# A change to a kernel

A Trainium2 kernel in raw Bass. Each change is traced through the code before it is run; then its result is given, and at the end why.

## The inputs

From the reference program:

~~~python
D_MODEL = 1024
BATCH = 1
SEQ = 1024
DEPTH = 1
CHUNK = 64
Q_BLOCK = 128
SB_HEADS = 8
SB_HEAD_DIM = 64
SB_WIDTH = SB_HEADS * SB_HEAD_DIM
CA_HEADS = 8
CA_HEAD_DIM = 64
CA_WIDTH = CA_HEADS * CA_HEAD_DIM
CA_LEFT_CHUNKS = 8
CA_BAND = (CA_LEFT_CHUNKS + 1) * CHUNK
CA_PAD = CA_LEFT_CHUNKS * CHUNK
REL_CLIP = 128
N_REL = 2 * REL_CLIP + 1
IN_COLS = 3 * SB_WIDTH + 3 * CA_WIDTH + 2 * D_MODEL
PEER_HEADS = 8
PEER_N_KEYS = 128
PEER_N_EXPERTS = PEER_N_KEYS * PEER_N_KEYS
PEER_QUERY_DIM = 256
PEER_HALF = PEER_QUERY_DIM // 2
PEER_TOPK = 16
PEER_TOKEN_BLOCK = 128
RMS_EPS = 1e-6
NEG_INF = -1e30
kernel_name = "hybrid_stickbreak_chunkattn_peer"
_drawn_inputs = setup_inputs
def setup_inputs(seed: int = 0) -> dict:
    key = jax.random.key(seed)
    ks = jax.random.split(key, 16)
    f32 = jnp.float32
    nrm = lambda k, shape, s: jax.random.normal(k, shape, f32) * s
    return {
        "x": nrm(ks[0], (BATCH, SEQ, D_MODEL), 1.0),
        "norm_mix": 1.0 + nrm(ks[1], (DEPTH, D_MODEL), 0.02),
        "w_in": nrm(ks[2], (DEPTH, D_MODEL, IN_COLS), D_MODEL ** -0.5),
        "w_sb_proj": nrm(ks[3], (DEPTH, SB_WIDTH, D_MODEL), SB_WIDTH ** -0.5),
        "w_ca_proj": nrm(ks[4], (DEPTH, CA_WIDTH, D_MODEL), CA_WIDTH ** -0.5),
        "ca_rel_bias": nrm(ks[5], (DEPTH, CA_HEADS, N_REL), 0.5),
        "w_out": nrm(ks[6], (DEPTH, D_MODEL, D_MODEL), D_MODEL ** -0.5),
        "norm_ffn": 1.0 + nrm(ks[7], (DEPTH, D_MODEL), 0.02),
        "peer_w_query": nrm(ks[8], (DEPTH, D_MODEL, PEER_HEADS * PEER_QUERY_DIM), D_MODEL ** -0.5),
        "peer_sub_keys": nrm(ks[9], (DEPTH, PEER_HEADS, 2, PEER_N_KEYS, PEER_HALF), PEER_HALF ** -0.5),
        "peer_u": nrm(ks[10], (DEPTH, PEER_N_EXPERTS, D_MODEL), D_MODEL ** -0.5),
        "peer_v": nrm(ks[11], (DEPTH, PEER_N_EXPERTS, D_MODEL), 0.5),
        "norm_final": 1.0 + nrm(ks[12], (D_MODEL,), 0.02),
    }
def setup_inputs(seed=0):
    import zlib
    import numpy as np
    out = dict(_drawn_inputs(seed))
    spreads = {}
    factors = {}
    for name, (base, spread) in spreads.items():
        noise = np.random.default_rng([zlib.crc32(name.encode()), seed]).standard_normal(out[name].shape)
        drawn = base * np.exp(spread * noise) if base else spread * noise
        out[name] = __import__('jax').numpy.asarray(drawn.astype(out[name].dtype))
    for name, factor in factors.items():
        out[name] = (out[name] * factor).astype(out[name].dtype)
    return out
~~~

## The kernel

This version passes the check below. Parts that the changes do not touch are left out, as marked.

~~~python
from contextlib import ExitStack
import concourse.bass as bass
from concourse import mybir
ALU = mybir.AluOpType
ACT = mybir.ActivationFunctionType
F32 = mybir.dt.float32
I32 = mybir.dt.int32
U32 = mybir.dt.uint32
AX_X = mybir.AxisListType.X
P = 128
D = 1024
S = 1024
NB = S // P
NC = D // P
HD = 64
HEADS = 8
WIDTH = HEADS * HD
NCT = WIDTH // P
HALF = 512
# ... lines 20 to 22 left out
LOWEST = -3.0e38
# ... lines 24 to 27 left out
PH = 8
NK = 128
NS = 2 * PH
TOPK = 16
NEXP = NK * NK
EXP_AND_LN = 6
NSEL = PH * TOPK
def normalise_and_project(nc, x, norm_mix, w_in, rel_reversed, ident, hT, qkT_dram, v_dram, ext_dram, bias_dram):
    XR = 4
    NW = 3
    with ExitStack() as ctx:
        def sb(name, shape, dt=F32):
            return ctx.enter_context(nc.sbuf_tensor(name, shape, dt))
        def sem(name):
            return ctx.enter_context(nc.semaphore(name))
# ... lines 43 to 55 left out
        turned = ctx.enter_context(nc.psum_tensor("turned", [P, 2, NC, P], F32))
        acc = ctx.enter_context(nc.psum_tensor("proj_acc", [P, 4, HALF], F32))
# ... lines 58 to 155 left out
        def _(pe):
            def turn(i):
                for j in range(XR):
                    pe.wait_ge(x_scaled, XR * i + j + 1)
                    pe.wait_ge(h_set, XR * i + j - 1 if j >= 2 or not isinstance(i, int) else 0)
                    for c in range(NC):
                        mm = nc.tensor.transpose(turned[:, j % 2, c, :], xs[:, j, c * P:(c + 1) * P], ident[:, :])
# ... lines 163 to 166 left out
            for a in range(2):
                for n in range(NW):
                    for u in range(UNITS):
# ... lines 170 to 174 left out
                        for c in range(NC):
# ... lines 176 to 181 left out
                            mm = nc.tensor.matmul(acc[:, u % 4, :], lhs, rhs, start=(c == 0), stop=(c == NC - 1))
                        mm.then_inc(acc_full, 1)
def stick_breaking(nc, qkT_dram, v_dram, neg_suffix, neg_ones, ident, masked, oT_dram):
    LARGE = 30.0
    SLOTS = 6
    AHEAD = 4
    STEPS = [(t, j, max(0, j - 4 * t) * P) for t in range(2) for j in range(4 * t + 3, -1, -1)]
    NSTEP = 2 * len(STEPS)
    step = [(h, *STEPS[i]) for i in range(len(STEPS)) for h in range(2)]
    LAST = [n for n, (h, t, j, c0) in enumerate(step) if j == 0]
    with ExitStack() as ctx:
        def sb(name, shape, dt=F32):
            return ctx.enter_context(nc.sbuf_tensor(name, shape, dt))
        def sem(name):
            return ctx.enter_context(nc.semaphore(name))
# ... lines 197 to 209 left out
        wts_set, wts_used, o_set, o_copied = sem("sb_wts"), sem("sb_wts_used"), sem("sb_o"), sem("sb_copied")
# ... lines 211 to 215 left out
        def _(sp):
            def turn(i):
                for h in range(2):
                    sp.wait_ge(wts_used, NSTEP * i)
                    row = i * P + h * HD
# ... lines 221 to 227 left out
        def _(pool):
            nc.gpsimd.memset(zeros[:, :], 0.0).then_inc(zeros_set, 1)
            pool.wait_ge(zeros_set, 1)
            def turn(i):
                for n, (h, t, j, c0) in enumerate(step):
                    first = j == 4 * t + 3
# ... lines 234 to 257 left out
        def _(pe):
            def scores(i, n):
# ... lines 260 to 264 left out
                mm = nc.tensor.matmul(z[:, n % SLOTS, c0:], qk[:, h, 1, j * P:(j + 1) * P],
                                      qk[:, h, 0, t * HALF + c0:(t + 1) * HALF], start=True, stop=True)
                if diag:
                    mm = nc.tensor.matmul(z[:, n % SLOTS, c0:c0 + P], ident[:, :], masked[:, :], start=False, stop=True,
                                          skip_group_check=True)
                mm.then_inc(z_set, 1)
            def after(i, n):
                h, t, j, c0 = step[n]
                pe.wait_ge(soft_set, NSTEP * i + n + 1)
                mm = nc.tensor.matmul(z[:, n % SLOTS, c0:], neg_suffix[:, :], soft[:, n % SLOTS, c0:],
                                      start=False, stop=True, skip_group_check=True)
                if j < 4 * t + 3:
                    old = max(0, j + 1 - 4 * t) * P
                    pe.wait_ge(total_set, TOTALS * i + adds_before(n - 1))
                    mm = nc.tensor.matmul(z[:, n % SLOTS, old:], neg_ones[:, :], total[:, h, old:],
                                          start=False, stop=True, skip_group_check=True)
                mm.then_inc(after_set, 1)
            def values(i, n):
# ... lines 283 to 286 left out
                mm = nc.tensor.matmul(o[:, h, c0:], v[:, h, j, :], wts[:, n % SLOTS, c0:],
# ... lines 288 to 304 left out
        def _(act):
            def log_part(i, n):
                h, t, j, c0 = step[n]
                act.wait_ge(low_set, NSTEP * i + n + 1)
                s = low[:, n % SLOTS, c0:]
                nc.scalar.activation(s, s, ACT.Exp).then_inc(exp_set, 1)
                act.wait_ge(exp_set, NSTEP * i + n + 1)
                nc.scalar.activation(s, s, ACT.Ln, bias=1.0).then_inc(log_set, 1)
            def weights(i, n):
                h, t, j, c0 = step[n]
# ... lines 315 to 317 left out
                nc.scalar.activation(wts[:, n % SLOTS, c0:], z[:, n % SLOTS, c0:], ACT.Exp).then_inc(wts_set, 1)
# ... lines 319 to 330 left out
        def _(dve):
            def limit(i, n):
                h, t, j, c0 = step[n]
                dve.wait_ge(z_set, NSTEP * i + n + 1)
                nc.vector.tensor_single_scalar(low[:, n % SLOTS, c0:], z[:, n % SLOTS, c0:], LARGE, ALU.min).then_inc(low_set, 1)
            def softplus(i, n):
                h, t, j, c0 = step[n]
# ... lines 338 to 341 left out
            def copy_out(i, k):
                n = LAST[k]
                h, t, j, c0 = step[n]
# ... lines 345 to 364 left out
def chunk_attention(nc, qkT_dram, v_dram, ident, bias_dram, oT_dram):
    SLOTS = 2
    step = [(h, qb, min(qb, 4) + 1) for qb in range(NB) for h in range(2)]
    NSTEP = len(step)
    PAIRS = HEADS // 2
    with ExitStack() as ctx:
        def sb(name, shape, dt=F32):
            return ctx.enter_context(nc.sbuf_tensor(name, shape, dt))
        def sem(name):
            return ctx.enter_context(nc.semaphore(name))
        qk = sb("ca_qk", [HD, 2, 2, S])
        v = sb("ca_v", [P, 2, NB, HD])
# ... lines 377 to 380 left out
        mass = sb("ca_mass", [P, 4])
# ... lines 382 to 384 left out
        turned = ctx.enter_context(nc.psum_tensor("ca_turned", [P, 2 * HALF], F32))
# ... lines 386 to 393 left out
        def _(sp):
            def turn(i):
                for h in range(2):
                    sp.wait_ge(o_set, NSTEP * i)
                    row = i * P + h * HD
                    for n in range(2):
                        sp.dma_start(qk[:, h, n, :], qkT_dram[1, n, bass.ds(row, HD), :]).then_inc(head_in[h], 16)
                    sp.dma_start(v[:, h, :, :], v_dram[1, :, bass.ds(row, HD)].rearrange("(b p) d -> p b d", p=P)).then_inc(head_in[h], 16)
# ... lines 402 to 407 left out
        def _(pool):
# ... lines 409 to 412 left out
            def turn(i):
                for n in range(NSTEP):
                    h, qb, nk = step[n]
                    pool.wait_ge(inv_set, NSTEP * i + n + 1)
                    row = prob[:, n % 4, 0:nk * P]
                    nc.gpsimd.tensor_tensor(row, row, inv[:, n % 4:n % 4 + 1].to_broadcast([P, nk * P]), ALU.mult).then_inc(prob_set, 1)
# ... lines 419 to 428 left out
        def _(pe):
            def scores(i, n):
                h, qb, nk = step[n]
# ... lines 432 to 435 left out
                for a in range(0, w, HALF):
                    b = min(w, a + HALF)
                    mm = nc.tensor.matmul(s[:, n % SLOTS, a:b], qk[:, h, 0, qb * P:(qb + 1) * P], qk[:, h, 1, k0 + a:k0 + b],
                                          start=True, stop=True)
                mm.then_inc(s_set, 1)
            def transpose_probs(i, n):
                h, qb, nk = step[n]
                pe.wait_ge(prob_set, NSTEP * i + n + 1)
                pe.wait_ge(probT_set, NSTEP * i + n)
                for b in range(nk):
                    mm = nc.tensor.transpose(turned[:, b * P:(b + 1) * P], prob[:, n % 4, b * P:(b + 1) * P], ident[:, :])
                mm.then_inc(turned_set, 1)
            def values(i, n):
                h, qb, nk = step[n]
# ... lines 450 to 452 left out
                for b in range(nk):
                    mm = nc.tensor.matmul(o[:, h, (qb % 4) * P:(qb % 4 + 1) * P], v[:, h, qb - nk + 1 + b, :], probT[:, n % 2, b, :],
                                          start=(b == 0), stop=(b == nk - 1))
                mm.then_inc(o_set, 1)
            def turn(i):
                for n in range(NSTEP + 3):
                    if n < NSTEP:
                        scores(i, n)
# ... lines 461 to 468 left out
        def _(act):
            def turn(i):
                for n in range(NSTEP + 1):
                    if n < NSTEP:
                        h, qb, nk = step[n]
                        act.wait_ge(neg_set, NSTEP * i + n + 1)
                        nc.scalar.activation(prob[:, n % 4, 0:nk * P], prob[:, n % 4, 0:nk * P], ACT.Exp, bias=neg_top[:, n % 4:n % 4 + 1],
                                             accum_out=mass[:, n % 4:n % 4 + 1]).then_inc(exp_set, 1)
                    if n >= 1:
                        m = n - 1
                        h, qb, nk = step[m]
# ... lines 480 to 487 left out
        def _(dve):
            def biased(i, n):
                h, qb, nk = step[n]
# ... lines 491 to 494 left out
                row = prob[:, n % 4, 0:nk * P]
                nc.vector.tensor_tensor(row, s[:, n % SLOTS, 0:nk * P], bias[:, h, BAND - nk * P:], ALU.add).then_inc(biased_set, 1)
                dve.wait_ge(biased_set, NSTEP * i + n + 1)
                nc.vector.tensor_reduce(neg_top[:, n % 4:n % 4 + 1], row, AX_X, ALU.max, negate=True).then_inc(neg_set, 1)
            def scaled(i, n):
                h, qb, nk = step[n]
                dve.wait_ge(exp_set, NSTEP * i + n + 1)
                nc.vector.reciprocal(inv[:, n % 4:n % 4 + 1], mass[:, n % 4:n % 4 + 1]).then_inc(inv_set, 1)
# ... lines 503 to 521 left out
def gate_and_merge(nc, w_in, w_sb_proj, w_ca_proj, hT, oT_dram, mT_dram):
    GATES = 6 * WIDTH
    with ExitStack() as ctx:
        def sb(name, shape, dt=F32):
            return ctx.enter_context(nc.sbuf_tensor(name, shape, dt))
        def sem(name):
            return ctx.enter_context(nc.semaphore(name))
        oT = sb("oT", [P, 2, NCT, S])
        wg = sb("w_gate", [P, 2, 2, NC, P])
        wp = sb("w_branch", [P, 2, 2, NCT, P])
        gate = sb("gate", [P, 2, 2, HALF])
        part = sb("part", [P, 2, 2, HALF])
        merged = sb("merged", [P, 2, HALF])
        acc = ctx.enter_context(nc.psum_tensor("merge_acc", [P, 2, 4, HALF], F32))
# ... lines 536 to 538 left out
        gate_set, part_set, merged_set = sem("gate_set"), sem("part_set"), sem("merged_set")
        stored = [sem("merge_stored0"), sem("merge_stored1")]
        PAIRS = NC // 2
# ... lines 542 to 546 left out
        def _(sp):
            def turn(i):
                for j in range(2):
                    if not isinstance(i, int):
# ... lines 551 to 560 left out
        def _(pool):
# ... lines 562 to 571 left out
            for u in range(2):
                pool.wait_ge(stored[u], 16 * NC)
        @block.tensor
        def _(pe):
            def turn(i):
                for j in range(2):
                    pe.wait_ge(w_loaded[j], 64 * i + 64)
                    for u in range(2):
                        cols = slice(u * HALF, (u + 1) * HALF)
                        n = 2 * j + u
                        pe.wait_ge(merged_set, 4 * i + n - 1 if n >= 2 else 4 * i)
                        for a in range(2):
                            for c in range(NC):
                                mm = nc.tensor.matmul(acc[:, u, a, :], wg[:, j, a, c, :], hT[:, c, cols], start=(c == 0), stop=(c == NC - 1))
                        mm.then_inc(gates_full, 1)
                        pe.wait_ge(o_in, 32)
                        for a in range(2):
                            for c in range(NCT):
                                mm = nc.tensor.matmul(acc[:, u, 2 + a, :], wp[:, j, a, c, :], oT[:, a, c, cols], start=(c == 0), stop=(c == NCT - 1))
                        mm.then_inc(branches_full, 1)
# ... lines 592 to 595 left out
        def _(act):
            def turn(i):
                for n in range(4):
# ... lines 599 to 601 left out
                    nc.scalar.activation(gate[:, u, :, :], acc[:, u, 0:2, :], ACT.Sigmoid).then_inc(gate_set, 1)
# ... lines 603 to 606 left out
        def _(dve):
            def turn(i):
                for n in range(4):
                    u = n % 2
                    dve.wait_ge(gate_set, 4 * i + n + 1)
                    dve.wait_ge(branches_full, 4 * i + n + 1)
                    dve.wait_ge(merged_set, 4 * i + n - 1 if n >= 2 else 4 * i)
                    nc.vector.tensor_tensor(part[:, u, :, :], gate[:, u, :, :], acc[:, u, 2:4, :], ALU.mult).then_inc(part_set, 1)
                    dve.wait_ge(part_set, 4 * i + n + 1)
                    dve.wait_ge(stored[u], 16 * (2 * i + n // 2))
                    nc.vector.tensor_tensor(merged[:, u, :], part[:, u, 0, :], part[:, u, 1, :], ALU.add).then_inc(merged_set, 1)
            turn(0)
            with dve.Fori(1, PAIRS) as i:
                turn(i)
def route_and_retrieve(nc, x, w_out, norm_ffn, w_query, keysT, expert_u, expert_v, norm_final, ident, mT_dram, out):
# ... lines 622 to 628 stand in the diff
        def sem(name):
            return ctx.enter_context(nc.semaphore(name))
        wo = sb("w_out_sb", [P, NC, D])
        wq = sb("w_query_sb", [P, NC, QG * HALF])
        keys = sb("keys", [P, NS, NK])
        g2 = sb("g2", [P, D])
        gf = sb("gf", [P, D])
        u_rows = sb("u_rows", [P, RU, D])
        v_rows = sb("v_rows", [P, RV, D])
        x1n, x1c = sb("x1_next", [P, D]), sb("x1_now", [P, D])
        h2n, h2c = sb("h2_next", [P, D]), sb("h2_now", [P, D])
        q = sb("query", [P, NS * NK])
        qT = sb("queryT", [P, NS, NK])
# ... lines 642 to 648 stand in the diff
        hot = scores2[:, :, :].rearrange("p a (b i) -> p (a b) i", i=TOPK)
        diag = sb("diag", [P, RV, P])
        tv = sb("top_values", [P, NS, TOPK])
        ti = sb("top_index", [P, NS, TOPK], U32)
        bv = sb("best_values", [P, PH, TOPK])
        bp = sb("best_pos", [P, PH, TOPK], U32)
        bij = sb("best_ij", [P, 2, NSEL], U32)
        eij = sb("expert_ij", [P, 2, NSEL])
        iota = sb("iota", [P, TOPK])
        shifted = sb("shifted", [P, PH, TOPK])
        mass = sb("gate_mass", [P, PH])
        minv = sb("gate_inv", [P, PH])
        gate_n, gate_c = sb("gate_next", [P, NSEL]), sb("gate_now", [P, NSEL])
        idx_n, idx_c = sb("index_next", [P, NSEL], I32), sb("index_now", [P, NSEL], I32)
        dots = sb("dots", [P, NSEL])
        gel = sb("gelu", [P, NSEL])
        wts = sb("expert_wts", [P, NSEL])
        eps = sb("eps2", [P, 1])
        ss, root, rstd = sb("ss2", [P, 1]), sb("root2", [P, 1]), sb("rstd2", [P, 1])
        ssy, rooty, rstdy = sb("ssy", [P, 1]), sb("rooty", [P, 1]), sb("rstdy", [P, 1])
        front = ctx.enter_context(nc.psum_tensor("front", [P, 4, HALF], F32))
        sums = ctx.enter_context(nc.psum_tensor("sums", [P, 2, HALF], F32))
        wo_in = [sem("wo_in0"), sem("wo_in1")]
        g2_in, keys_in, gf_in, eps_set, iota_set = sem("g2_in"), sem("keys_in"), sem("gf_in"), sem("eps2_set"), sem("iota_set")
        m_in, x_in = sem("m_in"), sem("xb_in")
        wq_in = [sem(f"wq_in{i}") for i in range(QG)]
        unit_full, unit_taken = sem("unit_full"), sem("unit_taken")
# ... lines 676 to 682 stand in the diff
        v_free, y_set, ysq_set, yroot_set, yrstd_set, yout_set = (sem("v_free"), sem("y_set"), sem("ysq_set"), sem("yroot_set"),
                                                                  sem("yrstd_set"), sem("yout_set"))
        y_stored, search_passed, pool_passed = sem("y_stored"), sem("search_passed"), sem("pool_passed")
        x_rows = x.rearrange("a (b p) d -> (a b) p d", p=P)
        out_rows = out.rearrange("a (b p) d -> (a b) p d", p=P)
        wq_rows = w_query[0].rearrange("(c p) n -> p c n", p=P)
        def unit(u, b):
            bank = front[:, u % 4, :]
            if u < 2:
                if u == 0:
                    nc.tensor.wait_ge(m_in, 16 * b + 16)
                nc.tensor.wait_ge(unit_taken, 14 * b)
                nc.tensor.wait_ge(wo_in[u], 16)
                for c in range(NC):
                    mm = nc.tensor.matmul(bank, mblk[:, c, :], wo[:, c, u * HALF:(u + 1) * HALF], start=(c == 0), stop=(c == NC - 1))
            elif u < 4:
                nc.tensor.wait_ge(h2_set, b + 1)
# ... lines 700 to 739 stand in the diff
        def search_x1(b, u):
            nc.vector.wait_ge(unit_full, 16 * b + u + 1)
            nc.vector.wait_ge(x_in, 16 * b + 16)
            cols = slice(u * HALF, (u + 1) * HALF)
            nc.vector.tensor_tensor(x1n[:, cols], front[:, u, :], x1n[:, cols], ALU.add).then_inc(x1_set, 1)
        def search_h2(b):
            nc.vector.wait_ge(root_set, b + 1)
# ... lines 747 to 835 stand in the diff
            if s in (UNIT_AT[0] + 2, UNIT_AT[1] + 2):
# ... lines 837 to 866 stand in the diff
                if a == 0:
                    search_block(0)
            sp.dma_start(g2[:, :], norm_ffn.to_broadcast([P, D])).then_inc(g2_in, 16)
            for g in range(QG):
                sp.dma_start(wq[:, :, g * HALF:(g + 1) * HALF], wq_rows[:, :, g * HALF:(g + 1) * HALF]).then_inc(wq_in[g], 16)
            sp.dma_start(keys[:, :, :], keysT).then_inc(keys_in, 16)
            sp.dma_start(gf[:, :], norm_final.rearrange("(a d) -> a d", a=1).to_broadcast([P, D])).then_inc(gf_in, 16)
            with sp.Fori(1, NB) as b:
                search_block(b)
        @block.gpsimd
        def _(pool):
            nc.gpsimd.iota(iota[:, :], [[1, TOPK]], base=0, channel_multiplier=0,
                           allow_small_or_imprecise_dtypes=True).then_inc(iota_set, 1)
            def gather_u(index, col, n, b):
                if b is not None:
                    pool.wait_ge(dot_set, SLOTS * b + n - RU + 1)
                    pool.sem_inc(pool_passed, 1)
                elif n >= RU:
                    pool.wait_ge(dot_set, n - RU + 1)
                pool.indirect_dma_start(u_rows[:, n % RU, :], None, expert_u[0], bass.IndirectOffsetOnAxis(index[:, col:col + 1], 0)).then_inc(u_in[n % RU], 16)
            def gather_v(n, b):
                pool.wait_ge(v_free, SLOTS * b + n + 1)
# ... lines 889 to 908 stand in the diff
            for n in range(TOPK):
                gather_u(idx_n, n, n, None)
            retrieve(0, False)
            with pool.Fori(1, NB - 1) as b:
                retrieve(b, False)
            retrieve(NB - 1, True)
        @block.tensor
        def _(pe):
            pe.sem_inc(v_free, RV)
            for u in range(16):
                unit(u, 0)
            def retrieve(b, last):
                for s in range(SLOTS):
# ... lines 922 to 924 left out
                    pe.wait_ge(v_in[s % RV], 16 * (SLOTS // RV) * b + 16 * (s // RV + 1))
                    for a in range(2):
                        mm = nc.tensor.matmul(sums[:, a, :], diag[:, s % RV, :], v_rows[:, s % RV, a * HALF:(a + 1) * HALF],
                                              start=(s == 0), stop=(s == SLOTS - 1))
                    mm.then_inc(v_free, 1)
                    if not last and unit_at(s) is not None:
                        unit(unit_at(s), b + 1)
            retrieve(0, False)
            with pe.Fori(1, NB - 1) as b:
                retrieve(b, False)
            retrieve(NB - 1, True)
# ... lines 936 to 950 stand in the diff
                act.wait_ge(yout_set, b + 1)
                act.dma_start(out_rows[bass.ds(b, 1)][0] if not isinstance(b, int) else out_rows[b], x1c[:, :]).then_inc(y_stored, 16)
            def retrieve(b, last):
                for s in range(SLOTS):
                    if s % TOPK == 0:
                        act.wait_ge(wts_set, PH * b + s // TOPK + 1)
                    act.wait_ge(v_free, SLOTS * b + s + 1)
# ... lines 958 to 966 stand in the diff
                retrieve(b, False)
            retrieve(NB - 1, True)
            act.wait_ge(y_stored, 16 * NB)
        @block.vector
        def _(dve):
# ... lines 972 to 979 stand in the diff
                nc.vector.tensor_tensor_reduce(row, row, h2, 1.0, 0.0, ALU.mult, ALU.add,
                                               dots[:, n % SLOTS:n % SLOTS + 1]).then_inc(dot_set, 1)
            def weigh(h, gate, b):
                dve.wait_ge(gel_set, PH * b + h + 1)
                hs = slice((h % PH) * TOPK, (h % PH) * TOPK + TOPK)
                if h:
                    dve.wait_ge(diag_set, SLOTS * b + TOPK * (h - PH + 1) if h >= PH else SLOTS * b)
                nc.vector.tensor_tensor(wts[:, hs], gel[:, hs], gate[:, hs], ALU.mult).then_inc(wts_set, 1)
# ... lines 988 to 997 stand in the diff
                    n = s + TOPK
                    if n < SLOTS:
# ... lines 1000 to 1014 stand in the diff
                nc.vector.reciprocal(rstdy[:, :], rooty[:, :]).then_inc(yrstd_set, 1)
# ... lines 1016 to 1023 stand in the diff
            with dve.Fori(1, NB - 1) as b:
                retrieve(b, False)
            retrieve(NB - 1, True)
def constants(nc, ident, neg_suffix, neg_ones, masked):
    with ExitStack() as ctx:
        filled = ctx.enter_context(nc.semaphore("filled"))
        block = ctx.enter_context(nc.Block())
        @block.gpsimd
        def _(pool):
            nc.gpsimd.memset(ident[:, :], 0.0).then_inc(filled, 1)
# ... lines 1034 to 1037 left out
            nc.gpsimd.affine_select(out=ident[:, :], in_=ident[:, :], compare_op=ALU.not_equal, fill=1.0,
# ... lines 1039 to 1043 left out
def program(nc, x, norm_mix, w_in, w_sb_proj, w_ca_proj, rel_reversed, w_out, norm_ffn, w_query, keysT,
# ... lines 1045 to 1053 left out
    with ExitStack() as ctx:
        ident, neg_suffix, neg_ones, masked = (ctx.enter_context(nc.sbuf_tensor(n, [P, P], F32))
                                               for n in ("ident", "neg_suffix", "neg_ones", "masked"))
        constants(nc, ident, neg_suffix, neg_ones, masked)
        with nc.sbuf_tensor("hT", [P, NC, S], F32) as hT:
            normalise_and_project(nc, x, norm_mix, w_in, rel_reversed, ident, hT, qkT_dram, v_dram, ext_dram, bias_dram)
            stick_breaking(nc, qkT_dram, v_dram, neg_suffix, neg_ones, ident, masked, oT_dram)
            chunk_attention(nc, qkT_dram, v_dram, ident, bias_dram, oT_dram)
            gate_and_merge(nc, w_in, w_sb_proj, w_ca_proj, hT, oT_dram, mT_dram)
        route_and_retrieve(nc, x, w_out, norm_ffn, w_query, keysT, expert_u, expert_v, norm_final, ident, mT_dram, out)
_INS = ["x", "norm_mix", "w_in", "w_sb_proj", "w_ca_proj", "ca_rel_bias", "w_out", "norm_ffn", "peer_w_query",
        "peer_sub_keys", "peer_u", "peer_v", "norm_final"]
def kernel(**inputs):
# ... lines 1067 to 1071 left out
    for name in _INS:
# ... lines 1073 to 1075 left out
        if name == "peer_sub_keys":
            a = a[0].transpose(3, 0, 1, 2).reshape(P, NS, NK)
# ... lines 1078 to 1083 left out
~~~

## The check

Each version is built for the chip and then run in the instruction-level simulator with its race detector on. The run must end, and the outputs must be finite and agree with the reference within bounds. A version can fail by a data race, a semaphore race, a deadlock, NaN or inf, wrong values, a read of memory that it has not written, or a refusal by the build. The simulator fills memory that was never written with NaN and refuses most reads of bytes that still belong to an earlier tile.

## Change 1, to the kernel above

~~~diff
--- before.py
+++ after.py
@@ -622,7 +622,10 @@
     RU = 4
     RV = 4
     SLOTS = NSEL
-    QG = PH * 2 * NK // HALF
+    QG = NS * NK // HALF
+    GH = PH // QG
+    GL = NS // QG
+    GE = GH * TOPK
     with ExitStack() as ctx:
         def sb(name, shape, dt=F32):
             return ctx.enter_context(nc.sbuf_tensor(name, shape, dt))
@@ -642,7 +645,7 @@
         scores = sb("scores", [P, NS, NK])
         scores2 = sb("scores2", [P, NS, NK])
         mblk = q[:, 0:D].rearrange("p (c t) -> p c t", t=P)
-        h2T = qT[:, 0:NC, :]
+        h2T = scores2[:, NS - NC:, :]
         junk = scores2[:, 0:NC, :].rearrange("p a n -> p (a n)")
         cand = q[:, :].rearrange("p (h n) -> p h n", h=PH)
         cand2 = qT[:, :, :].rearrange("p (h a) n -> p h (a n)", a=2)
@@ -676,7 +679,7 @@
         x1_set, sq_set, root_set, rstd_set, h2_set = sem("x1_set"), sem("sq2_set"), sem("root2_set"), sem("rstd2_set"), sem("h2_set")
         search = sem("search")
         shift_set, gexp_set, gate_set = sem("shift_set"), sem("gexp_set"), sem("gate_n_set")
-        idx_set, idx_moved, now_set = sem("idx_set"), sem("idx_moved"), sem("now_set")
+        idx_set, idx_moved, gate_moved, now_set = sem("idx_set"), sem("idx_moved"), sem("gate_moved"), sem("now_set")
         u_in = [sem(f"u_in{i}") for i in range(RU)]
         v_in = [sem(f"v_in{i}") for i in range(RV)]
         dot_set, gel_set, wts_set, diag_set = sem("dot_set"), sem("gel_set"), sem("expert_wts_set"), sem("diag_set")
@@ -700,40 +703,38 @@
                 for c in range(4):
                     k = 4 * (u - 2) + c
                     mm = nc.tensor.transpose(bank[:, c * P:(c + 1) * P], h2n[:, k * P:(k + 1) * P], ident[:, :])
-            elif u < 8:
-                nc.tensor.wait_ge(unit_taken, 14 * b + 2)
-                g = u - 4
+            elif (u - 4) % 3 == 0:
+                nc.tensor.wait_ge(unit_taken, 14 * b + max(2, u - 5))
+                g = (u - 4) // 3
                 nc.tensor.wait_ge(wq_in[g], 16)
                 for c in range(NC):
                     mm = nc.tensor.matmul(bank, h2T[:, c, :], wq[:, c, g * HALF:(g + 1) * HALF], start=(c == 0), stop=(c == NC - 1))
-            elif u < 12:
-                nc.tensor.wait_ge(unit_taken, 14 * b + 2 + (u - 8) + 1)
-                for c in range(4):
-                    k = 4 * (u - 8) + c
-                    mm = nc.tensor.transpose(bank[:, c * P:(c + 1) * P], q[:, k * P:(k + 1) * P], ident[:, :])
             else:
-                nc.tensor.wait_ge(unit_taken, 14 * b + 6 + (u - 12) + 1)
-                nc.tensor.wait_ge(keys_in, 16)
-                for c in range(4):
-                    k = 4 * (u - 12) + c
-                    mm = nc.tensor.matmul(bank[:, c * P:(c + 1) * P], qT[:, k, :], keys[:, k, :], start=True, stop=True)
+                nc.tensor.wait_ge(unit_taken, 14 * b + u - 2)
+                for c in range(GL):
+                    k = GL * ((u - 4) // 3) + c
+                    if (u - 4) % 3 == 1:
+                        mm = nc.tensor.transpose(bank[:, c * P:(c + 1) * P], q[:, k * P:(k + 1) * P], ident[:, :])
+                    else:
+                        nc.tensor.wait_ge(keys_in, 16)
+                        mm = nc.tensor.matmul(bank[:, c * P:(c + 1) * P], qT[:, k, :], keys[:, k, :], start=True, stop=True)
             mm.then_inc(unit_full, 1)
         def take(u, b):
             nc.scalar.wait_ge(unit_full, 16 * b + u + 1)
-            if u < 8:
-                nc.scalar.wait_ge(idx_set, b)
+            nc.scalar.wait_ge(idx_set, QG * b)
+            g = (u - 4) // 3
             if u < 4:
                 dst = h2T[:, 4 * (u - 2):4 * (u - 1), :]
-            elif u < 8:
-                dst = q[:, (u - 4) * HALF:(u - 3) * HALF]
-            elif u < 12:
-                dst = qT[:, 4 * (u - 8):4 * (u - 7), :]
+            elif (u - 4) % 3 == 0:
+                dst = q[:, g * HALF:(g + 1) * HALF]
+            elif (u - 4) % 3 == 1:
+                dst = qT[:, GL * g:GL * (g + 1), :]
             else:
-                dst = scores[:, 4 * (u - 12):4 * (u - 11), :]
+                dst = scores[:, GL * g:GL * (g + 1), :]
             nc.scalar.activation(dst, front[:, u % 4, :], ACT.Copy).then_inc(unit_taken, 1)
         def search_norm_act(b):
             nc.scalar.wait_ge(x1_set, 2 * b + 2)
-            nc.scalar.wait_ge(idx_set, b)
+            nc.scalar.wait_ge(idx_set, QG * b - 2 if not isinstance(b, int) or b else 0)
             nc.scalar.activation(junk, x1n[:, :], ACT.Square, accum_out=ss[:, :]).then_inc(sq_set, 1)
             nc.scalar.wait_ge(sq_set, b + 1)
             nc.scalar.activation(root[:, :], ss[:, :], ACT.Sqrt, scale=1.0 / D, bias=eps[:, 0:1]).then_inc(root_set, 1)
@@ -747,89 +748,91 @@
             nc.vector.reciprocal(rstd[:, :], root[:, :]).then_inc(rstd_set, 1)
             nc.vector.wait_ge(rstd_set, b + 1)
             nc.vector.scalar_tensor_tensor(h2n[:, :], x1n[:, :], rstd[:, 0:1], g2[:, :], op0=ALU.mult, op1=ALU.mult).then_inc(h2_set, 1)
-        LISTS, SUMS, PICK = 5 * NS, 5 * NS + 1, 5 * NS + 1 + 5 * PH
+        LISTS, SUMS, PICK = 5 * GL, 5 * GL + 1, 5 * GL + 1 + 5 * GH
         NSEARCH = PICK + 10
-        def after_step(b, n):
-            nc.vector.wait_ge(search, NSEARCH * b + n)
-            nc.vector.sem_inc(search_passed, 1)
-        def search_lists(b, r):
-            rnd = r // 4
-            if r == 0:
-                nc.vector.wait_ge(unit_taken, 14 * b + 14)
-            if r % 4 == 0:
-                after_step(b, rnd * NS)
-            for l in range(4 * (r % 4), 4 * (r % 4) + 4):
-                if rnd == 0:
-                    step = nc.vector.max(tv[:, l, 0:8], scores[:, l, :])
-                elif rnd == 1:
-                    step = nc.vector.max_index(ti[:, l, 0:8], tv[:, l, 0:8], scores[:, l, :])
-                elif rnd == 2:
-                    step = nc.vector.match_replace(scores2[:, l, :], tv[:, l, 0:8], scores[:, l, :], LOWEST)
-                elif rnd == 3:
-                    step = nc.vector.max(tv[:, l, 8:16], scores2[:, l, :])
+        PIECES = 20
+        def search_piece(b, g, piece):
+            def after_step(n):
+                nc.vector.wait_ge(search, QG * NSEARCH * b + NSEARCH * g + n)
+                nc.vector.sem_inc(search_passed, 1)
+            lists, heads, experts = slice(GL * g, GL * g + GL), slice(GH * g, GH * g + GH), slice(GE * g, GE * g + GE)
+            if piece < 5:
+                if piece == 0:
+                    nc.vector.wait_ge(unit_taken, 14 * b + 5 + 3 * g)
+                if piece == 2:
+                    nc.vector.wait_ge(unit_full, 16 * b + 14)
+                if piece or g or not isinstance(b, int) or b:
+                    after_step(piece * GL)
+                for l in range(GL * g, GL * g + GL):
+                    if piece == 0:
+                        step = nc.vector.max(tv[:, l, 0:8], scores[:, l, :])
+                    elif piece == 1:
+                        step = nc.vector.max_index(ti[:, l, 0:8], tv[:, l, 0:8], scores[:, l, :])
+                    elif piece == 2:
+                        step = nc.vector.match_replace(scores2[:, l, :], tv[:, l, 0:8], scores[:, l, :], LOWEST)
+                    elif piece == 3:
+                        step = nc.vector.max(tv[:, l, 8:16], scores2[:, l, :])
+                    else:
+                        step = nc.vector.max_index(ti[:, l, 8:16], tv[:, l, 8:16], scores2[:, l, :])
+                    step.then_inc(search, 1)
+            elif piece == 5:
+                after_step(LISTS)
+                first = tv[:, lists, :][:, 0::2, :].unsqueeze(3).to_broadcast([P, GH, TOPK, TOPK])
+                second = tv[:, lists, :][:, 1::2, :].unsqueeze(2).to_broadcast([P, GH, TOPK, TOPK])
+                nc.vector.tensor_tensor(cand[:, heads, :].rearrange("p h (i j) -> p h i j", j=TOPK), first, second, ALU.add).then_inc(search, 1)
+            elif piece < 11:
+                rnd = piece - 6
+                after_step(SUMS + rnd * GH)
+                for h in range(GH * g, GH * g + GH):
+                    if rnd == 0:
+                        step = nc.vector.max(bv[:, h, 0:8], cand[:, h, :])
+                    elif rnd == 1:
+                        step = nc.vector.max_index(bp[:, h, 0:8], bv[:, h, 0:8], cand[:, h, :])
+                    elif rnd == 2:
+                        step = nc.vector.match_replace(cand2[:, h, :], bv[:, h, 0:8], cand[:, h, :], LOWEST)
+                    elif rnd == 3:
+                        step = nc.vector.max(bv[:, h, 8:16], cand2[:, h, :])
+                    else:
+                        step = nc.vector.max_index(bp[:, h, 8:16], bv[:, h, 8:16], cand2[:, h, :])
+                    step.then_inc(search, 1)
+            elif piece == 11:
+                after_step(PICK)
+                flat = bp[:, heads, :].rearrange("p h k -> p (h k)")
+                nc.vector.tensor_single_scalar(bij[:, 0, experts], flat, 4, ALU.logical_shift_right).then_inc(search, 1)
+                nc.vector.tensor_single_scalar(bij[:, 1, experts], flat, TOPK - 1, ALU.bitwise_and).then_inc(search, 1)
+                nc.vector.tensor_tensor(shifted[:, heads, :], bv[:, heads, :], bv[:, heads, 0:1].to_broadcast([P, GH, TOPK]), ALU.subtract).then_inc(shift_set, 1)
+            elif piece < 18:
+                side, part = (piece - 12) // 3, (piece - 12) % 3
+                after_step(PICK + 2 + piece - 12)
+                rows = hot[:, experts, :]
+                if part == 0:
+                    pos = bij[:, side, experts].unsqueeze(2).to_broadcast([P, GE, TOPK])
+                    nc.vector.tensor_tensor(rows, pos, iota[:, :].unsqueeze(1).to_broadcast([P, GE, TOPK]), ALU.is_equal).then_inc(search, 1)
+                elif part == 1:
+                    rows4 = rows.rearrange("p (h k) i -> p h k i", h=GH)
+                    key = ti[:, lists, :][:, side::2, :].unsqueeze(2).to_broadcast([P, GH, TOPK, TOPK])
+                    nc.vector.tensor_tensor(rows4, rows4, key, ALU.mult).then_inc(search, 1)
                 else:
-                    step = nc.vector.max_index(ti[:, l, 8:16], tv[:, l, 8:16], scores2[:, l, :])
-                step.then_inc(search, 1)
-        def search_sums(b):
-            after_step(b, LISTS)
-            first = tv[:, 0::2, :].unsqueeze(3).to_broadcast([P, PH, TOPK, TOPK])
-            second = tv[:, 1::2, :].unsqueeze(2).to_broadcast([P, PH, TOPK, TOPK])
-            nc.vector.tensor_tensor(cand.rearrange("p h (i j) -> p h i j", j=TOPK), first, second, ALU.add).then_inc(search, 1)
-        def search_best(b, r):
-            rnd = r // 2
-            if r % 2 == 0:
-                after_step(b, SUMS + rnd * PH)
-            for h in range(4 * (r % 2), 4 * (r % 2) + 4):
-                if rnd == 0:
-                    step = nc.vector.max(bv[:, h, 0:8], cand[:, h, :])
-                elif rnd == 1:
-                    step = nc.vector.max_index(bp[:, h, 0:8], bv[:, h, 0:8], cand[:, h, :])
-                elif rnd == 2:
-                    step = nc.vector.match_replace(cand2[:, h, :], bv[:, h, 0:8], cand[:, h, :], LOWEST)
-                elif rnd == 3:
-                    step = nc.vector.max(bv[:, h, 8:16], cand2[:, h, :])
-                else:
-                    step = nc.vector.max_index(bp[:, h, 8:16], bv[:, h, 8:16], cand2[:, h, :])
-                step.then_inc(search, 1)
-        def search_pick(b, r):
-            flat = bp[:, :, :].rearrange("p h k -> p (h k)")
-            if r == 0:
-                after_step(b, PICK)
-                nc.vector.tensor_single_scalar(bij[:, 0, :], flat, 4, ALU.logical_shift_right).then_inc(search, 1)
-                nc.vector.tensor_single_scalar(bij[:, 1, :], flat, TOPK - 1, ALU.bitwise_and).then_inc(search, 1)
-                after_step(b, PICK + 2)
-                nc.vector.tensor_tensor(shifted[:, :, :], bv[:, :, :], bv[:, :, 0:1].to_broadcast([P, PH, TOPK]), ALU.subtract).then_inc(shift_set, 1)
-            elif r < 7:
-                side, part = (r - 1) // 3, (r - 1) % 3
-                after_step(b, PICK + 2 + r - 1)
-                if part == 0:
-                    pos = bij[:, side, :].unsqueeze(2).to_broadcast([P, NSEL, TOPK])
-                    row = iota[:, :].unsqueeze(1).to_broadcast([P, NSEL, TOPK])
-                    nc.vector.tensor_tensor(hot, pos, row, ALU.is_equal).then_inc(search, 1)
-                elif part == 1:
-                    hot4 = hot.rearrange("p (h k) i -> p h k i", h=PH)
-                    key = ti[:, side::2, :].unsqueeze(2).to_broadcast([P, PH, TOPK, TOPK])
-                    nc.vector.tensor_tensor(hot4, hot4, key, ALU.mult).then_inc(search, 1)
-                else:
-                    nc.vector.tensor_reduce(eij[:, side, :], hot, AX_X, ALU.add).then_inc(search, 1)
-            elif r == 7:
-                after_step(b, PICK + 8)
-                nc.vector.wait_ge(idx_moved, b)
-                nc.vector.scalar_tensor_tensor(idx_n[:, :], eij[:, 0, :], float(NK), eij[:, 1, :], op0=ALU.mult, op1=ALU.add).then_inc(idx_set, 1)
-                nc.vector.wait_ge(gexp_set, b + 1)
-                nc.vector.tensor_reduce(mass[:, :], shifted[:, :, :], AX_X, ALU.add).then_inc(search, 1)
-                after_step(b, PICK + 9)
-                nc.vector.reciprocal(minv[:, :], mass[:, :]).then_inc(search, 1)
+                    nc.vector.tensor_reduce(eij[:, side, experts], rows, AX_X, ALU.add).then_inc(search, 1)
+            elif piece == 18:
+                after_step(PICK + 8)
+                nc.vector.wait_ge(idx_moved, QG * (b - 1) + g + 1 if not isinstance(b, int) or b else 0)
+                nc.vector.scalar_tensor_tensor(idx_n[:, experts], eij[:, 0, experts], float(NK), eij[:, 1, experts],
+                                               op0=ALU.mult, op1=ALU.add).then_inc(idx_set, 1)
+                nc.vector.wait_ge(gexp_set, QG * b + g + 1)
+                nc.vector.tensor_reduce(mass[:, heads], shifted[:, heads, :], AX_X, ALU.add).then_inc(search, 1)
+                after_step(PICK + 9)
+                nc.vector.reciprocal(minv[:, heads], mass[:, heads]).then_inc(search, 1)
             else:
-                after_step(b, PICK + 10)
-                nc.vector.tensor_tensor(gate_n[:, :].rearrange("p (h k) -> p h k", h=PH), shifted[:, :, :],
-                                        minv[:, :].unsqueeze(2).to_broadcast([P, PH, TOPK]), ALU.mult).then_inc(gate_set, 1)
-        def search_exp(b):
-            nc.scalar.wait_ge(shift_set, b + 1)
-            nc.scalar.activation(shifted[:, :, :], shifted[:, :, :], ACT.Exp).then_inc(gexp_set, 1)
-        UNIT_AT = [4, 12, 20, 22, 24, 32, 40, 48, 54, 56, 58, 60, 62, 64, 66, 68]
-        LISTS_AT, SUMS_AT = 71, 91
-        BEST_AT, PICK_AT = 92, 102
+                after_step(PICK + 10)
+                nc.vector.tensor_tensor(gate_n[:, experts].rearrange("p (h k) -> p h k", h=GH), shifted[:, heads, :],
+                                        minv[:, heads].unsqueeze(2).to_broadcast([P, GH, TOPK]), ALU.mult).then_inc(gate_set, 1)
+        def search_exp(b, g):
+            heads = slice(GH * g, GH * g + GH)
+            nc.scalar.wait_ge(shift_set, QG * b + g + 1)
+            nc.scalar.activation(shifted[:, heads, :], shifted[:, heads, :], ACT.Exp).then_inc(gexp_set, 1)
+        UNIT_AT = [4, 12, 20, 22, 24, 30, 32, 36, 42, 44, 48, 54, 56, 60, 66, 68]
+        GROUP_AT = [34, 55, 76, 97]
         def unit_at(s):
             return UNIT_AT.index(s) if s in UNIT_AT else None
         def search_dve(s, b):
@@ -837,30 +840,34 @@
                 search_x1(b, 0 if s < UNIT_AT[1] else 1)
             if s == UNIT_AT[1] + 3:
                 search_h2(b)
-            if LISTS_AT <= s < SUMS_AT:
-                search_lists(b, s - LISTS_AT)
-            if s == SUMS_AT:
-                search_sums(b)
-            if BEST_AT <= s < PICK_AT:
-                search_best(b, s - BEST_AT)
-            if PICK_AT <= s < PICK_AT + 9:
-                search_pick(b, s - PICK_AT)
+            for g in range(QG):
+                if GROUP_AT[g] <= s < GROUP_AT[g] + PIECES:
+                    search_piece(b, g, s - GROUP_AT[g])
         def search_act(s, b):
             if s == UNIT_AT[1] + 2:
                 search_norm_act(b)
-            u = unit_at(s - 2) if s >= 2 else None
+            u = unit_at(s - 1) if s else None
             if u is not None and u >= 2:
                 take(u, b)
-            if s == PICK_AT + 2:
-                search_exp(b)
+            for g in range(QG):
+                if s == GROUP_AT[g] + 14:
+                    search_exp(b, g)
+        def late_dve(s):
+            for k in (2 * s, 2 * s + 1):
+                if k < 2 * PIECES:
+                    search_piece(0, 2 + k // PIECES, k % PIECES)
+        def late_act(s):
+            for g in range(2):
+                if s == (g * PIECES + 12) // 2:
+                    search_exp(0, 2 + g)
         block = ctx.enter_context(nc.Block())
         @block.sync
         def _(sp):
             def search_block(b):
                 sp.wait_ge(unit_full, 16 * b)
-                sp.wait_ge(idx_set, b)
+                sp.wait_ge(idx_set, QG * b - 2 if not isinstance(b, int) else 0)
                 sp.dma_start(mblk, mT_dram.rearrange("(c p) t -> p c t", p=P)[:, :, bass.ds(b * P, P)]).then_inc(m_in, 16)
-                sp.wait_ge(now_set, 3 * b)
+                sp.wait_ge(now_set, 2 * b)
                 sp.dma_start(x1n[:, :], x_rows[bass.ds(b, 1)][0]).then_inc(x_in, 16)
             for a in range(2):
                 sp.dma_start(wo[:, :, a * HALF:(a + 1) * HALF], w_out[0].rearrange("(c p) n -> p c n", p=P)[:, :, a * HALF:(a + 1) * HALF]).then_inc(wo_in[a], 16)
@@ -889,20 +896,27 @@
                 pool.sem_inc(pool_passed, 1)
                 pool.indirect_dma_start(v_rows[:, n % RV, :], None, expert_v[0], bass.IndirectOffsetOnAxis(idx_c[:, n:n + 1], 0)).then_inc(v_in[n % RV], 16)
             def retrieve(b, last):
-                for n in range(RU):
-                    pool.wait_ge(u_in[n], 16 * (SLOTS // RU) * b + 16 * (TOPK // RU))
-                for n in range(RV):
-                    pool.wait_ge(v_in[n], 16 * (SLOTS // RV) * b)
-                pool.wait_ge(idx_set, b + 1)
-                pool.sem_inc(pool_passed, 1)
-                nc.gpsimd.tensor_copy(idx_c[:, :], idx_n[:, :]).then_inc(idx_moved, 1)
-                pool.wait_ge(idx_moved, b + 1)
+                def move_indices(g):
+                    if not isinstance(b, int) or b:
+                        for n in range(RU):
+                            pool.wait_ge(u_in[n], 16 * (SLOTS // RU) * (b - 1) + 16 * (GE // RU) * (g + 1))
+                        for n in range(RV):
+                            pool.wait_ge(v_in[n], 16 * (SLOTS // RV) * (b - 1) + 16 * (GE // RV) * (g + 1))
+                    pool.wait_ge(idx_set, QG * b + g + 1)
+                    pool.sem_inc(pool_passed, 1)
+                    experts = slice(GE * g, GE * g + GE)
+                    nc.gpsimd.tensor_copy(idx_c[:, experts], idx_n[:, experts]).then_inc(idx_moved, 1)
+                    pool.wait_ge(idx_moved, QG * b + g + 1)
+                    pool.sem_inc(pool_passed, 1)
                 for s in range(SLOTS):
+                    for g in range(QG):
+                        if s == max(0, GE * g - TOPK):
+                            move_indices(g)
                     if s + TOPK < SLOTS:
                         gather_u(idx_c, s + TOPK, s + TOPK, b)
                     elif not last:
                         if s + TOPK == SLOTS:
-                            pool.wait_ge(idx_set, b + 2)
+                            pool.wait_ge(idx_set, QG * (b + 1) + 1)
                         gather_u(idx_n, s + TOPK - SLOTS, s + TOPK, b)
                     gather_v(s, b)
             pool.wait_ge(idx_set, 1)
@@ -936,15 +950,18 @@
         @block.scalar
         def _(act):
             act.wait_ge(eps_set, 1)
-            for s in range(SLOTS):
-                search_act(s, 0)
+            search_norm_act(0)
+            for u in range(2, 16):
+                take(u, 0)
+                if u == 9:
+                    search_exp(0, 0)
             def gelu(h, b):
                 act.wait_ge(dot_set, SLOTS * b + TOPK * h + TOPK)
                 hs = slice((h % PH) * TOPK, (h % PH) * TOPK + TOPK)
                 nc.scalar.activation(gel[:, hs], dots[:, hs], ACT.Gelu).then_inc(gel_set, 1)
             def finish(b):
                 act.wait_ge(y_set, b + 1)
-                act.wait_ge(idx_set, min(b + 2, NB) if isinstance(b, int) else b + 2)
+                act.wait_ge(idx_set, min(QG * (b + 2), QG * NB) if isinstance(b, int) else QG * (b + 2))
                 nc.scalar.activation(junk, x1c[:, :], ACT.Square, accum_out=ssy[:, :]).then_inc(ysq_set, 1)
                 act.wait_ge(ysq_set, b + 1)
                 nc.scalar.activation(rooty[:, :], ssy[:, :], ACT.Sqrt, scale=1.0 / D, bias=eps[:, 0:1]).then_inc(yroot_set, 1)
@@ -958,9 +975,12 @@
                     nc.scalar.activation(diag[:, s % RV, :], ident[:, :], ACT.Copy, scale=wts[:, s:s + 1]).then_inc(diag_set, 1)
                     if s % TOPK == TOPK - 1 and not (last and s == SLOTS - 1):
                         gelu(s // TOPK + 1, b)
+                    if isinstance(b, int) and b == 0:
+                        late_act(s)
                     if not last:
                         search_act(s, b + 1)
                 finish(b)
+            search_exp(0, 1)
             gelu(0, 0)
             retrieve(0, False)
             with act.Fori(1, NB - 1) as b:
@@ -972,8 +992,11 @@
             nc.vector.memset(eps[:, :], EPS).then_inc(eps_set, 1)
             dve.wait_ge(g2_in, 16)
             dve.wait_ge(iota_set, 1)
-            for s in range(SLOTS):
-                search_dve(s, 0)
+            for u in range(2):
+                search_x1(0, u)
+            search_h2(0)
+            for piece in range(PIECES):
+                search_piece(0, 0, piece)
             def dot(n, h2, b):
                 row = u_rows[:, n % RU, :]
                 dve.wait_ge(u_in[n % RU], 16 * (SLOTS // RU) * b + 16 * (n // RU + 1))
@@ -988,10 +1011,14 @@
             def retrieve(b, last):
                 dve.wait_ge(dot_set, SLOTS * b + TOPK)
                 nc.vector.tensor_copy(h2c[:, :], h2n[:, :]).then_inc(now_set, 1)
-                dve.wait_ge(wts_set, PH * b + 1)
-                nc.vector.tensor_copy(gate_c[:, :], gate_n[:, :]).then_inc(now_set, 1)
-                dve.wait_ge(now_set, 3 * b + 2)
+                dve.wait_ge(now_set, 2 * b + 1)
                 for s in range(SLOTS):
+                    for g in range(QG):
+                        if s == max(0, GE * g - 2):
+                            dve.wait_ge(wts_set, PH * b + 2 * g + 1)
+                            dve.wait_ge(gate_set, QG * b + g + 1)
+                            experts = slice(GE * g, GE * g + GE)
+                            nc.vector.tensor_copy(gate_c[:, experts], gate_n[:, experts]).then_inc(gate_moved, 1)
                     if s == 1:
                         dve.wait_ge(y_stored, 16 * b)
                         nc.vector.tensor_copy(x1c[:, :], x1n[:, :]).then_inc(now_set, 1)
@@ -1000,15 +1027,18 @@
                         dot(n, h2c[:, :], b)
                     elif not last:
                         dot(n, h2n[:, :], b)
+                    if isinstance(b, int) and b == 0:
+                        late_dve(s)
                     if not last:
                         search_dve(s, b + 1)
                     if n % TOPK == TOPK - 1:
                         if n < SLOTS:
+                            dve.wait_ge(gate_moved, QG * b + n // GE + 1)
                             weigh(n // TOPK, gate_c, b)
                         elif not last:
-                            dve.wait_ge(gate_set, b + 2)
+                            dve.wait_ge(gate_set, QG * (b + 1) + 1)
                             weigh(n // TOPK, gate_n, b)
-                dve.wait_ge(now_set, 3 * b + 3)
+                dve.wait_ge(now_set, 2 * b + 2)
                 dve.wait_ge(v_free, SLOTS * b + SLOTS + RV)
                 nc.vector.tensor_tensor(x1c[:, :], sums[:, :, :].rearrange("p a n -> p (a n)"), x1c[:, :], ALU.add).then_inc(y_set, 1)
                 dve.wait_ge(yroot_set, b + 1)
@@ -1016,8 +1046,10 @@
                 dve.wait_ge(yrstd_set, b + 1)
                 dve.wait_ge(gf_in, 16)
                 nc.vector.scalar_tensor_tensor(x1c[:, :], x1c[:, :], rstdy[:, 0:1], gf[:, :], op0=ALU.mult, op1=ALU.mult).then_inc(yout_set, 1)
-            for n in range(TOPK):
-                dot(n, h2n[:, :], 0)
+            for piece in range(PIECES):
+                if piece < TOPK:
+                    dot(piece, h2n[:, :], 0)
+                search_piece(0, 1, piece)
             dve.wait_ge(gate_set, 1)
             weigh(0, gate_n, 0)
             retrieve(0, False)
~~~

### Trace

1. Hunks in order.
- Constants: QG = 16·128/512 = 4, GH = 2, GL = 4, GE = 32.
- h2T moves from qT to `scores2[:, 8:, :]`. junk stays on scores2[0:8], and mblk is still q[:, 0:1024].
- New semaphore gate_moved.
- `unit`: for u ≥ 4, kinds now cycle by (u-4)%3 as projection, transpose, key scores, with new unit_taken waits over four PSUM banks of front.
- `take`: destinations regrouped, and every take waits `idx_set, QG * b`.
- search_norm_act: idx_set wait becomes QG·b-2.
- Search split into 20 pieces per group of 2 heads; new UNIT_AT and GROUP_AT; late_dve and late_act for block 0.
- sync: waits on idx_set and now_set rescaled.
- gpsimd: idx_c moved in four parts.
- scalar: block 0 prologue is norm, takes 2..15 with an exp after u = 9; finish rescaled.
- vector: prologue runs x1, h2, then group 0's 20 pieces, then dots mixed with group 1; gate_c moved in four parts.

2. Views by group. Does a group touch another group's bytes? hot rows 32g..32g+31 of 16 elements are scores2 lists 4g..4g+3. cand heads 2g, 2g+1 are q columns 512g..512g+511. cand2 for the same heads is qT slots 4g..4g+3. These are disjoint per group. The two overlaps are with h2T (groups 2 and 3 of scores2) and with junk and mblk (groups 0 and 1).

3. PE waits for block 0. Takes exist only for u ≥ 2, so unit_taken after take(u) is u-1.
- unit 4: waits 2 (takes 2, 3), giving h2T complete; bank 0's earlier reader, search_x1(0), precedes h2_set, which unit 2 awaited.
- unit 5: waits 3 = take(4), q group 0. unit 6: waits 4 = take(5), qT.
- unit 7: waits max(2, 2) = 2; bank 3 was emptied by take(3).
- unit 8: 6 = take(7). unit 9: 7 = take(8).
- unit 10: 5 = take(6), bank 2. unit 11: `14 * b + u - 2` = 9 = take(10).
- unit 12: 10 = take(11). unit 13: max(2, 8) = 8 = take(9), bank 1. unit 14: 12 = take(13). unit 15: 13.
Each bank and each source is covered by the right count, so the data side of this table holds.

4. h2T against match_replace. Piece 2 of groups 2 and 3 writes scores2[8:16], which units 4, 7, 10 and 13 read. The closing line is `nc.vector.wait_ge(unit_full, 16 * b + 14)`: the fourteenth increment is unit 13's. Note that the condition is only `piece == 2`, so it applies to group 0 as well.

5. Can the block 0 prologue meet that wait? The three queues, in program order:
- PE: `for u in range(16): unit(u, 0)`, where unit u ends with `mm.then_inc(unit_full, 1)`.
- ACT: `search_norm_act(0)`, takes 2..9, then `if u == 9: search_exp(0, 0)`, then take(10).
- DVE: search_x1 twice, search_h2, then `for piece in range(PIECES): search_piece(0, 0, piece)`.
ACT: after take(9), unit_taken = 8. search_exp(0, 0) waits `shift_set, QG * b + g + 1` = 1. The only increment of shift_set is in piece 11.
DVE: piece 0 waits unit_taken ≥ 5, met by take(6). Piece 1 waits search ≥ 4, met. Piece 2 waits unit_full ≥ 14. Piece 11 stands behind piece 2 on the same queue.
PE: units 0..9 complete, so unit_full = 10. Unit 10 waits 5, met, so unit_full = 11. Unit 11 waits unit_taken ≥ 9, but the value is 8.

6. Could something else raise either count? unit_taken is incremented only by take's `activation(...).then_inc(unit_taken, 1)`; the x1 reads increment x1_set. unit_full is incremented once per unit. PE reaches unit 13 only after units 11 and 12 in its own stream, and unit 12 needs take(11) too. Unit 13's own requirement of 8 would be met, but it is queued behind unit 11. take(10) sits behind the exp on ACT.
The cycle is: unit 11 waits for take(10); take(10) follows search_exp(0, 0); that waits for piece 11; piece 11 follows piece 2; piece 2 waits for unit 13; unit 13 follows unit 11. No schedule breaks it, since every link is an in-order wait.

7. Steady state, for contrast: in retrieve, take(10, b+1) falls at s = 49 and take(13) at 55, while group 0's exp is at 34+14 = 48. DVE piece 2 of group 0 is at s = 36 and waits for unit 13, which PE issues at s = 54. DVE stalled at s = 36 supplies dots only to n = 52, and ACT needs wts_set from the weigh for expert group 3 at s = 48, which DVE issues at n = 63, s = 47. So PE could not reach s = 54 either. That would be a second cycle, later than the first.

8. Anything that would fail before the prologue stalls? The earlier four functions are unchanged. Junk writes scores2[0:8] before any piece; sq_set is awaited by ACT before the takes. mblk in q[:, 0:1024] is read by units 0 and 1, and take(4) writes q only after unit_full 5. The sync queue's search_block(0) waits zero values. Pool waits `idx_set, 1` and issues nothing onto shared rows. No race is seen in this stretch.

9. Build side: the new slices keep partition dim 0 at 128. The widest new patterns ([P, 2, 16, 16]) have the same rank as the old [P, 8, 16, 16] ones. h2T is an SBUF view, legal as stationary operand and ACT output. No buffer is added, and one semaphore is. The late indices (late_dve k up to 39, so s up to 19) and the partial index moves are never reached.

10. Weighing: the hang of steps 5 and 6 is certain and comes in the first block, with unit_taken at 8, unit_full at 11 and shift_set at 0. Nothing earlier on the printed lines produces a race or a bad value. The forecast is a deadlock among PE, ACT and DVE in the prologue of route_and_retrieve.

Verdict before the run: it deadlocks (chance of passing: 2 in 100).

### Result

The version deadlocked.

~~~text
DeadlockException: Deadlock detected!
simulate(): machine quiescent with 14 timeline(s) still parked — deadlock:
  Core 0: DVE waits for PE, PE waits for ACT, ACT waits for DVE.
  The program has branches, so an instruction said to be still to come may never run.
  Core 0: DVE is stuck at I-12345 (EventSemaphore, just before kernel.py:772): unit_full (Sem180) is 11 and must be >= 14. PE I-8756 (Matmult, kernel.py:717) would add 1, but comes 3 instructions after I-8753, where PE is stuck; 36 more instructions would add to it.
  Core 0: PE is stuck at I-8753 (Matmult, kernel.py:717): unit_taken (Sem181) is 8 and must be >= 9. ACT I-10982 (Activation, kernel.py:734) would add 1, but comes 2 instructions after I-10979, where ACT is stuck; 33 more instructions would add to it.
  Core 0: ACT is stuck at I-10979 (Activation, kernel.py:833): shift_set (Sem188) is 0 and must be >= 1. DVE I-12389 (TensorTensor, kernel.py:803) would add 1, but comes 35 instructions after I-12345, where DVE is stuck; 11 more instructions would ad
~~~

## Trying a fix

Step 5 found it: DVE wants unit_full 14 at 11, PE unit_taken 9 at 8, ACT shift_set 1 at 0. Only groups 2 and 3 write the bytes of h2T, which that wait guards. Likewise DVE's gate copy at s = 30 wants wts_set 3 before s = 31 issues `weigh(2)`; ask for 2g.

~~~diff
--- before.py
+++ after.py
@@ -760,5 +760,5 @@
                 if piece == 0:
                     nc.vector.wait_ge(unit_taken, 14 * b + 5 + 3 * g)
-                if piece == 2:
+                if piece == 2 and GL * g >= NS - NC:
                     nc.vector.wait_ge(unit_full, 16 * b + 14)
                 if piece or g or not isinstance(b, int) or b:
@@ -1016,5 +1016,5 @@
                     for g in range(QG):
                         if s == max(0, GE * g - 2):
-                            dve.wait_ge(wts_set, PH * b + 2 * g + 1)
+                            dve.wait_ge(wts_set, PH * b + max(1, 2 * g))
                             dve.wait_ge(gate_set, QG * b + g + 1)
                             experts = slice(GE * g, GE * g + GE)
~~~

Group 0 now reaches piece 11 without unit 13, so ACT passes the exp and take(10) frees unit 11. Groups 2 and 3 still wait before writing h2T's bytes. The gate copies ask for counts 1, 2, 4 and 6, all issued by then, and later weighs still await gate_moved. The risk is a race or a crossed wait in the never-run steady state, where the recounted steps of PE, ACT, DVE and Pool appear to fit. Chance of passing: 84 in 100.

The patched version passed the check.

The run confirms both hunks together: the prologue cycle is gone and all blocks end with right values in the check (the patched version was not run on a chip). Neither hunk was tested alone, so the wts_set one is not proven needed by a run. The patch cures the fault. It adds no order and gives up no part of the change; groups 2 and 3 keep their wait before writing h2T's bytes.

## Why change 1 failed

A wait whose increment lies behind it in a cycle of in-order queues never ends; this follows from the code and the message. Before the change, h2T lay in qT and the search began only after `unit_taken, 14 * b + 14`, when every unit was done.

The second fault has the one-queue form of the rule: an engine cannot wait for a count that needs an increment it issues later itself, and only DVE's weighs raise wts_set. The gate copy formerly stood once, before the loop, and asked for `PH * b + 1`, already issued.

A chip would hang too; the Trainium skill's page Debugging Trainium Hangs lists unsatisfiable semaphore waits as a cause.

The trace in hindsight. The forecast was right, by the real cause; steps 5 and 6 decided it.

Step 7 is false in two places: "take(13) at 55" is 61, and "unit 13, which PE issues at s = 54" is s = 60; unit 11 is at 54. Its cycle at s = 36 stands with 60, but it would not be met next: the wts_set wait at s = 30, which the trace never examined, would stop DVE earlier. The patched version has neither, and its run ends. No run met either later hang by itself. No deciding step rested on left-out lines.

To carry over. When work is split into parts and interleaved across engines, check each wait for the parts that do not need it, and trace every wait against the queue position of its increment, including increments that the waiting engine itself issues later.
